# Second block's mixer: the Pool engine's convolution taps, and where the vector engine joins the fourth channel chunk's partial sums around the attention tail

A Trainium2 kernel in raw Bass, reviewed for correctness before it was run.

## The reference

~~~python
import jax, jax.numpy as jnp
from jax import lax
import numpy as np
D_MODEL = 1024
BATCH = 1
SEQ = 256
DEPTH = 2
CHUNK = 64
D_MIX = D_MODEL
POOL_WINDOWS = (2, 4, 8, 16)
N_POOL_GROUPS = len(POOL_WINDOWS)
D_POOL = D_MIX // 4
POOL_GC = D_POOL // N_POOL_GROUPS
D_SGU = D_MIX // 2
SGU_HEADS = 4
SGU_HD = D_SGU // SGU_HEADS
SGU_BLOCK = 128
D_CONV = D_MIX - D_POOL - D_SGU
CONV_W = 3
D_IN = D_POOL + 2 * D_SGU + 3 * D_CONV
SPLITS = (D_POOL, D_POOL + D_SGU, D_POOL + 2 * D_SGU, D_POOL + 2 * D_SGU + D_CONV, D_POOL + 2 * D_SGU + 2 * D_CONV)
D_FF = (7 * D_MODEL) // 2
N_EXPERTS = 8
TOP_K = 2
N_DENSE = (DEPTH + 1) // 2
N_MOE = DEPTH // 2
EPS = 1e-6
def rmsnorm(x, g):
    xf = x.astype(jnp.float32)
    y = xf * lax.rsqrt(jnp.mean(xf * xf, axis=-1, keepdims=True) + EPS)
    return (y * g.astype(jnp.float32)).astype(x.dtype)
def layernorm(x, g, b):
    xf = x.astype(jnp.float32)
    mu = jnp.mean(xf, axis=-1, keepdims=True)
    var = jnp.mean(jnp.square(xf - mu), axis=-1, keepdims=True)
    y = (xf - mu) * lax.rsqrt(var + EPS)
    return (y * g.astype(jnp.float32) + b.astype(jnp.float32)).astype(x.dtype)
def swiglu(h, w_gate, w_up, w_down):
    return (jax.nn.silu(h @ w_gate) * (h @ w_up)) @ w_down
def pool_mixer(a, pool_w, pool_scale):
    bsz, seq, _ = a.shape
    af = a.astype(jnp.float32).reshape(bsz, seq, N_POOL_GROUPS, POOL_GC)
    cs = jnp.cumsum(af, axis=1)
    pos = jnp.arange(seq)
    outs = []
    for g, w in enumerate(POOL_WINDOWS):
        c = cs[:, :, g]
        c_prev = jnp.pad(c, ((0, 0), (w, 0), (0, 0)))[:, :seq]
        count = jnp.minimum(pos + 1, w).astype(jnp.float32)[None, :, None]
        outs.append((c - c_prev) / count - af[:, :, g])
    d = jnp.stack(outs, axis=2).astype(a.dtype)
    y = jnp.einsum("bsgc,gcd->bsgd", d, pool_w)
    return y.reshape(bsz, seq, D_POOL) * pool_scale
def sgu_mixer(u, v, ln_g, ln_b, w_s, b_s):
    bsz, seq, _ = u.shape
    n_blk = seq // SGU_BLOCK
    vn = layernorm(v, ln_g, ln_b).reshape(bsz, n_blk, SGU_BLOCK, SGU_HEADS, SGU_HD)
    cid = jnp.arange(SGU_BLOCK) // CHUNK
    mask = (cid[:, None] >= cid[None, :]).astype(w_s.dtype)
    mixed = jnp.einsum("hij,bnjhc->bnihc", w_s * mask, vn) + b_s.T[None, None, :, :, None]
    return u * mixed.reshape(bsz, seq, D_SGU)
def short_conv_mixer(gb, gc, xc, conv_w):
    z = gc * xc
    zc = lax.conv_general_dilated(
        z, conv_w[:, None, :], window_strides=(1,), padding=[(CONV_W - 1, 0)],
        dimension_numbers=("NWC", "WIO", "NWC"), feature_group_count=D_CONV)
    return gb * zc
def token_mixer(h, w_in, pool_w, pool_scale, sgu_ln_g, sgu_ln_b, sgu_w, sgu_b, conv_w, group_g, w_out):
    p = h @ w_in
    a, u, v, gb, gc, xc = jnp.split(p, list(SPLITS), axis=-1)
    y_a = pool_mixer(a, pool_w, pool_scale)
    y_b = sgu_mixer(u, v, sgu_ln_g, sgu_ln_b, sgu_w, sgu_b)
    y_c = short_conv_mixer(gb, gc, xc, conv_w)
    y = jnp.concatenate([
        rmsnorm(y_a, group_g[:D_POOL]),
        rmsnorm(y_b, group_g[D_POOL:D_POOL + D_SGU]),
        rmsnorm(y_c, group_g[D_POOL + D_SGU:]),
    ], axis=-1)
    return y @ w_out
def moe_ffn(h, router_w, router_b, w_gate, w_up, w_down):
    bsz, seq, d = h.shape
    t = h.reshape(bsz * seq, d)
    logits = t.astype(jnp.float32) @ router_w.astype(jnp.float32) + router_b.astype(jnp.float32)
    top_v, top_i = lax.top_k(logits, TOP_K)
    gates = jax.nn.softmax(top_v, axis=-1)
    combine = jnp.sum(jax.nn.one_hot(top_i, N_EXPERTS, dtype=jnp.float32) * gates[..., None], axis=1)
    out = jnp.zeros((bsz * seq, d), jnp.float32)
    for e in range(N_EXPERTS):
        y_e = swiglu(t, w_gate[e], w_up[e], w_down[e])
        out = out + combine[:, e:e + 1] * y_e.astype(jnp.float32)
    return out.astype(h.dtype).reshape(bsz, seq, d)
def first_inputs(seed: int = 0) -> dict:
    key = jax.random.key(seed)
    ks = jax.random.split(key, 24)
    def nrm(k, shape, scale):
        return jax.random.normal(k, shape, jnp.float32) * scale
    return {
        "x": nrm(ks[0], (BATCH, SEQ, D_MODEL), 1.0),
        "norm1_g": 1.0 + nrm(ks[1], (DEPTH, D_MODEL), 0.05),
        "w_in": nrm(ks[2], (DEPTH, D_MODEL, D_IN), D_MODEL ** -0.5),
        "pool_w": nrm(ks[3], (DEPTH, N_POOL_GROUPS, POOL_GC, POOL_GC), POOL_GC ** -0.5),
        "pool_scale": 1.0 + nrm(ks[4], (DEPTH, D_POOL), 0.1),
        "sgu_ln_g": 1.0 + nrm(ks[5], (DEPTH, D_SGU), 0.05),
        "sgu_ln_b": nrm(ks[6], (DEPTH, D_SGU), 0.02),
        "sgu_w": nrm(ks[7], (DEPTH, SGU_HEADS, SGU_BLOCK, SGU_BLOCK), SGU_BLOCK ** -0.5),
        "sgu_b": 1.0 + nrm(ks[8], (DEPTH, SGU_HEADS, SGU_BLOCK), 0.05),
        "conv_w": nrm(ks[9], (DEPTH, CONV_W, D_CONV), CONV_W ** -0.5),
        "group_g": 1.0 + nrm(ks[10], (DEPTH, D_MIX), 0.05),
        "w_out": nrm(ks[11], (DEPTH, D_MIX, D_MODEL), D_MIX ** -0.5),
        "norm2_g": 1.0 + nrm(ks[12], (DEPTH, D_MODEL), 0.05),
        "ffn_w_gate": nrm(ks[13], (N_DENSE, D_MODEL, D_FF), D_MODEL ** -0.5),
        "ffn_w_up": nrm(ks[14], (N_DENSE, D_MODEL, D_FF), D_MODEL ** -0.5),
        "ffn_w_down": nrm(ks[15], (N_DENSE, D_FF, D_MODEL), D_FF ** -0.5),
        "router_w": nrm(ks[16], (N_MOE, D_MODEL, N_EXPERTS), D_MODEL ** -0.5),
        "router_b": nrm(ks[17], (N_MOE, N_EXPERTS), 0.01),
        "moe_w_gate": nrm(ks[18], (N_MOE, N_EXPERTS, D_MODEL, D_FF), D_MODEL ** -0.5),
        "moe_w_up": nrm(ks[19], (N_MOE, N_EXPERTS, D_MODEL, D_FF), D_MODEL ** -0.5),
        "moe_w_down": nrm(ks[20], (N_MOE, N_EXPERTS, D_FF, D_MODEL), D_FF ** -0.5),
        "final_g": 1.0 + nrm(ks[21], (D_MODEL,), 0.05),
    }
def first_block(x, norm1_g, w_in, pool_w, pool_scale, sgu_ln_g, sgu_ln_b, sgu_w, sgu_b, conv_w,
              group_g, w_out, norm2_g, ffn_w_gate, ffn_w_up, ffn_w_down, router_w, router_b,
              moe_w_gate, moe_w_up, moe_w_down, final_g):
    for l in range(DEPTH):
        h = rmsnorm(x, norm1_g[l])
        x = x + token_mixer(h, w_in[l], pool_w[l], pool_scale[l], sgu_ln_g[l], sgu_ln_b[l],
                            sgu_w[l], sgu_b[l], conv_w[l], group_g[l], w_out[l])
        h = rmsnorm(x, norm2_g[l])
        j = l // 2
        if l % 2 == 0:
            x = x + swiglu(h, ffn_w_gate[j], ffn_w_up[j], ffn_w_down[j])
        else:
            x = x + moe_ffn(h, router_w[j], router_b[j], moe_w_gate[j], moe_w_up[j], moe_w_down[j])
    return rmsnorm(x, final_g)
Q_BLOCK = 128
D_MIX_2 = D_MODEL
N_HEADS = 8
QK_NOPE = 64
QK_ROPE = 32
QK_DIM = QK_NOPE + QK_ROPE
V_DIM = 64
Q_LORA = 384
KV_LORA = 256
ATTN_W = N_HEADS * V_DIM
CONV_W_2 = D_MIX_2 - ATTN_W
CONV_K = 31
D_FF_2 = 2816
ROPE_THETA = 10000.0
IN_COLS = Q_LORA + KV_LORA + QK_ROPE + 2 * CONV_W_2
def rms_norm(x, g):
    xf = x.astype(jnp.float32)
    y = xf * lax.rsqrt(jnp.mean(xf * xf, axis=-1, keepdims=True) + EPS)
    return (y * g.astype(jnp.float32)).astype(x.dtype)
def layer_norm(x, g, b):
    xf = x.astype(jnp.float32)
    mu = jnp.mean(xf, axis=-1, keepdims=True)
    xc = xf - mu
    y = xc * lax.rsqrt(jnp.mean(xc * xc, axis=-1, keepdims=True) + EPS)
    return (y * g.astype(jnp.float32) + b.astype(jnp.float32)).astype(x.dtype)
def swiglu_2(x, w_gate, w_up, w_down):
    return (jax.nn.silu(x @ w_gate) * (x @ w_up)) @ w_down
def rope_tables(seq_len):
    pos = jnp.arange(seq_len, dtype=jnp.float32)
    inv_freq = 1.0 / (ROPE_THETA ** (jnp.arange(0, QK_ROPE, 2, dtype=jnp.float32) / QK_ROPE))
    ang = pos[:, None] * inv_freq[None, :]
    return jnp.cos(ang), jnp.sin(ang)
def apply_rope(x, cos, sin):
    xf = x.astype(jnp.float32)
    half = QK_ROPE // 2
    x1, x2 = xf[..., :half], xf[..., half:]
    c, s = cos[None, :, None, :], sin[None, :, None, :]
    out = jnp.concatenate([x1 * c - x2 * s, x1 * s + x2 * c], axis=-1)
    return out.astype(x.dtype)
def chunk_causal_attention(q, k, v):
    b, h, s, _ = q.shape
    scale = QK_DIM ** -0.5
    outs = []
    for i in range(s // Q_BLOCK):
        q0 = i * Q_BLOCK
        k_end = q0 + Q_BLOCK
        qs = q[:, :, q0:k_end]
        ks = k[:, :, :k_end]
        vs = v[:, :, :k_end]
        scores = jnp.einsum('bhqd,bhkd->bhqk', qs, ks).astype(jnp.float32) * scale
        q_chunk = (q0 + jnp.arange(Q_BLOCK)) // CHUNK
        k_chunk = jnp.arange(k_end) // CHUNK
        allowed = k_chunk[None, :] <= q_chunk[:, None]
        scores = jnp.where(allowed[None, None], scores, -1e30)
        probs = jax.nn.softmax(scores, axis=-1).astype(vs.dtype)
        outs.append(jnp.einsum('bhqk,bhkd->bqhd', probs, vs))
    out = jnp.concatenate(outs, axis=1)
    return out.reshape(b, s, h * V_DIM)
def mla_group(c_q_raw, c_kv_raw, k_pe_raw, q_lat_g, w_uq, kv_lat_g, w_ukv, q_g, k_g, cos, sin):
    b, s, _ = c_q_raw.shape
    q = (rms_norm(c_q_raw, q_lat_g) @ w_uq).reshape(b, s, N_HEADS, QK_DIM)
    kv = (rms_norm(c_kv_raw, kv_lat_g) @ w_ukv).reshape(b, s, N_HEADS, QK_NOPE + V_DIM)
    k_nope, v = kv[..., :QK_NOPE], kv[..., QK_NOPE:]
    k_pe = jnp.broadcast_to(k_pe_raw[:, :, None, :], (b, s, N_HEADS, QK_ROPE))
    k = jnp.concatenate([k_nope, k_pe], axis=-1)
    q = rms_norm(q, q_g)
    k = rms_norm(k, k_g)
    q = jnp.concatenate([q[..., :QK_NOPE], apply_rope(q[..., QK_NOPE:], cos, sin)], axis=-1)
    k = jnp.concatenate([k[..., :QK_NOPE], apply_rope(k[..., QK_NOPE:], cos, sin)], axis=-1)
    q = jnp.transpose(q, (0, 2, 1, 3))
    k = jnp.transpose(k, (0, 2, 1, 3))
    v = jnp.transpose(v, (0, 2, 1, 3))
    return chunk_causal_attention(q, k, v)
def conv_group(u_raw, conv_w, conv_b, ln_g, ln_b):
    a, g = u_raw[..., :CONV_W_2], u_raw[..., CONV_W_2:]
    u = a * jax.nn.sigmoid(g)
    y = lax.conv_general_dilated(
        u, conv_w[:, None, :].astype(u.dtype),
        window_strides=(1,), padding=[(CONV_K - 1, 0)],
        dimension_numbers=('NWC', 'WIO', 'NWC'),
        feature_group_count=CONV_W_2)
    y = y + conv_b
    return jax.nn.silu(layer_norm(y, ln_g, ln_b))
def second_inputs(seed: int = 0) -> dict:
    key = jax.random.key(seed)
    ks = jax.random.split(key, 24)
    L, D, F = DEPTH, D_MODEL, D_FF_2
    def w(k, shape, fan_in):
        return jax.random.normal(k, shape, jnp.float32) * (fan_in ** -0.5)
    def gain(k, shape):
        return 1.0 + 0.02 * jax.random.normal(k, shape, jnp.float32)
    def bias(k, shape):
        return 0.02 * jax.random.normal(k, shape, jnp.float32)
    return {
        "x": jax.random.normal(ks[0], (BATCH, SEQ, D), jnp.float32),
        "ffn1_norm": gain(ks[1], (L, D)),
        "ffn1_w_gate": w(ks[2], (L, D, F), D),
        "ffn1_w_up": w(ks[3], (L, D, F), D),
        "ffn1_w_down": w(ks[4], (L, F, D), F),
        "mix_norm": gain(ks[5], (L, D)),
        "w_in": w(ks[6], (L, D, IN_COLS), D),
        "q_latent_norm": gain(ks[7], (L, Q_LORA)),
        "w_uq": w(ks[8], (L, Q_LORA, N_HEADS * QK_DIM), Q_LORA),
        "kv_latent_norm": gain(ks[9], (L, KV_LORA)),
        "w_ukv": w(ks[10], (L, KV_LORA, N_HEADS * (QK_NOPE + V_DIM)), KV_LORA),
        "q_norm": gain(ks[11], (L, QK_DIM)),
        "k_norm": gain(ks[12], (L, QK_DIM)),
        "conv_w": w(ks[13], (L, CONV_K, CONV_W_2), CONV_K),
        "conv_b": bias(ks[14], (L, CONV_W_2)),
        "conv_ln_g": gain(ks[15], (L, CONV_W_2)),
        "conv_ln_b": bias(ks[16], (L, CONV_W_2)),
        "w_out": w(ks[17], (L, D_MIX_2, D), D_MIX_2),
        "ffn2_norm": gain(ks[18], (L, D)),
        "ffn2_w_gate": w(ks[19], (L, D, F), D),
        "ffn2_w_up": w(ks[20], (L, D, F), D),
        "ffn2_w_down": w(ks[21], (L, F, D), F),
        "post_norm": gain(ks[22], (L, D)),
    }
def second_block(x, ffn1_norm, ffn1_w_gate, ffn1_w_up, ffn1_w_down, mix_norm, w_in,
              q_latent_norm, w_uq, kv_latent_norm, w_ukv, q_norm, k_norm,
              conv_w, conv_b, conv_ln_g, conv_ln_b, w_out,
              ffn2_norm, ffn2_w_gate, ffn2_w_up, ffn2_w_down, post_norm):
    cos, sin = rope_tables(x.shape[1])
    o_kv = Q_LORA
    o_pe = Q_LORA + KV_LORA
    o_cv = Q_LORA + KV_LORA + QK_ROPE
    for l in range(DEPTH):
        x = x + 0.5 * swiglu_2(rms_norm(x, ffn1_norm[l]), ffn1_w_gate[l], ffn1_w_up[l], ffn1_w_down[l])
        h = rms_norm(x, mix_norm[l])
        p = h @ w_in[l]
        attn = mla_group(p[..., :o_kv], p[..., o_kv:o_pe], p[..., o_pe:o_cv],
                         q_latent_norm[l], w_uq[l], kv_latent_norm[l], w_ukv[l],
                         q_norm[l], k_norm[l], cos, sin)
        conv = conv_group(p[..., o_cv:], conv_w[l], conv_b[l], conv_ln_g[l], conv_ln_b[l])
        x = x + jnp.concatenate([attn, conv], axis=-1) @ w_out[l]
        x = x + 0.5 * swiglu_2(rms_norm(x, ffn2_norm[l]), ffn2_w_gate[l], ffn2_w_up[l], ffn2_w_down[l])
        x = rms_norm(x, post_norm[l])
    return x
def setup_inputs(seed=0):
    out = dict(first_inputs(seed))
    for name, value in second_inputs(seed + 1).items():
        if name != "x":
            out[name + "_2"] = value
    return out
def reference(
    x, norm1_g, w_in, pool_w, pool_scale, sgu_ln_g, sgu_ln_b, sgu_w, sgu_b, conv_w, group_g,
    w_out, norm2_g, ffn_w_gate, ffn_w_up, ffn_w_down, router_w, router_b, moe_w_gate, moe_w_up,
    moe_w_down, final_g, ffn1_norm_2, ffn1_w_gate_2, ffn1_w_up_2, ffn1_w_down_2, mix_norm_2,
    w_in_2, q_latent_norm_2, w_uq_2, kv_latent_norm_2, w_ukv_2, q_norm_2, k_norm_2, conv_w_2,
    conv_b_2, conv_ln_g_2, conv_ln_b_2, w_out_2, ffn2_norm_2, ffn2_w_gate_2, ffn2_w_up_2,
    ffn2_w_down_2, post_norm_2,
):
    x = first_block(
        x, norm1_g, w_in, pool_w, pool_scale, sgu_ln_g, sgu_ln_b, sgu_w, sgu_b, conv_w, group_g,
        w_out, norm2_g, ffn_w_gate, ffn_w_up, ffn_w_down, router_w, router_b, moe_w_gate,
        moe_w_up, moe_w_down, final_g,
    )
    return second_block(
        x, ffn1_norm_2, ffn1_w_gate_2, ffn1_w_up_2, ffn1_w_down_2, mix_norm_2, w_in_2,
        q_latent_norm_2, w_uq_2, kv_latent_norm_2, w_ukv_2, q_norm_2, k_norm_2, conv_w_2,
        conv_b_2, conv_ln_g_2, conv_ln_b_2, w_out_2, ffn2_norm_2, ffn2_w_gate_2, ffn2_w_up_2,
        ffn2_w_down_2, post_norm_2,
    )
_drawn_inputs = setup_inputs
def setup_inputs(seed=0):
    import zlib
    import numpy as np
    out = dict(_drawn_inputs(seed))
    spreads = {}
    factors = {'sgu_ln_b': 2.846,
     'router_b': 3.614,
     'ffn1_norm_2': 4.349,
     'mix_norm_2': 4.208,
     'q_latent_norm_2': 8.0,
     'kv_latent_norm_2': 8.0,
     'q_norm_2': 8.0,
     'k_norm_2': 8.0,
     'conv_ln_g_2': 4.111,
     'conv_ln_b_2': 4.411,
     'ffn2_norm_2': 5.109}
    for name, (base, spread) in spreads.items():
        noise = np.random.default_rng([zlib.crc32(name.encode()), seed]).standard_normal(out[name].shape)
        drawn = base * np.exp(spread * noise) if base else spread * noise
        out[name] = __import__('jax').numpy.asarray(drawn.astype(out[name].dtype))
    for name, factor in factors.items():
        out[name] = (out[name] * factor).astype(out[name].dtype)
    return out
~~~

## The kernel before

This version passed the check below.

Parts that the change does not touch are left out, as marked.

~~~python
from contextlib import ExitStack
import numpy as np
import concourse.bass as bass
from concourse import mybir
F32 = mybir.dt.float32
F32R = mybir.dt.float32r
I32 = mybir.dt.int32
ACT = mybir.ActivationFunctionType
ALU = mybir.AluOpType
AX = mybir.AxisListType.X
P = 128
T = 256
TT = T // P
D = 1024
KD = D // P
F1 = 3584
F2 = 2816
FW = 256
NE = 8
PIECE = KD * FW
RING = 6
HRING = 3
EPS = 1e-6
DP, DS, DC = 256, 512, 256
WINDOWS = (2, 4, 8, 16)
PAD = 16
SH = 4
CW = 3
NH, QK, NOPE, ROPE, VD = 8, 96, 64, 32, 64
QL, KVL = 384, 256
CK = 31
CK_V = 15
CK_B = 8
CK_P = 26
CPAD = CK - 1
TOKW = QL + KVL + ROPE
NEG = -1e30
SCALE = float(QK) ** -0.5
THETA = 10000.0
STEPS1 = F1 // FW
WIDE = 2 * FW
STEPSW = F1 // WIDE
# ... lines 43 to 48 left out
CONV_A, CONV_G = QL + KVL + ROPE, QL + KVL + ROPE + 512
# ... lines 50 to 53 left out
GATED = (0, 1, 2, 9)
# ... lines 55 to 88 left out
def chan_rows():
# ... lines 90 to 100 left out
    for l in range(2):
# ... lines 102 to 108 left out
        put(0, ("sb", l), "sgu_b", l, SH)
        put(1 + l, ("cw2", l), "conv_w_2", l, CK * 4)
    return rows
def build(nc, A, rope, hide, g_rows, y_rows, out):
    stages = plan()
    with ExitStack() as ctx:
        def sb(name, shape, dt=F32):
            return ctx.enter_context(nc.sbuf_tensor(name, shape, dt))
        def sem(name):
            return ctx.enter_context(nc.semaphore(name))
# ... lines 119 to 125 left out
        diag = nc.alloc_sbuf_tensor_at("diag", [P, CK_P - CK_V, P], F32, offset=nc.sbuf_base)
        ptap = nc.alloc_sbuf_tensor_at("ptap", [P, 2, T], F32, offset=nc.sbuf_base + 4 * (CK_P - CK_V) * P)
        part = sb("part", [P, 2, T])
        gsum = sb("gsum", [P, 2, T])
# ... lines 130 to 146 left out
        rbc = sb("rbc", [P, T])
        rbc2 = sb("rbc2", [P, T])
        junk = sb("junk", [P, TT, D], mybir.dt.bfloat16)
        ropet = sb("ropet", [P, TT, ROPE])
# ... lines 151 to 194 left out
        ARENA = 53 * 1024
# ... lines 196 to 239 left out
        upad = s3("upad", [P, 4, CPAD + T])
        acc = s3("acc", [P, 4, T])
        at_p = base + s3.at
        latsq = nc.alloc_sbuf_tensor_at("latsq", [P, 5, T], F32, offset=at_p)
# ... lines 244 to 259 left out
        banks = ctx.enter_context(nc.psum_tensor("banks", [P, 8, 512], F32))
        bank = [banks[:, i, :] for i in range(8)]
        DOWN = (2, 3, 4, 5)
        GATE, UP, TURNED_H = 0, 1, 7
        GATE2, UP2 = 0, 6
        LAST_BANKS = (6, 7, 4, 5)
        TURN = (6, 7, 2, 4)
        R_BANK = 5
# ... lines 268 to 312 left out
        E = {}
# ... lines 314 to 349 left out
        HALVES = ((0, 0), (0, 1), (1, 0), (1, 1))
# ... lines 351 to 355 left out
        V_BANKS, U_BANKS = (0, 1), (6, 7)
        EDGES, MIDDLE = (0, 1, 6, 7), (2, 3, 4, 5)
        KV_BANKS = ((0, 2), (1, 3))
        Q_BANKS = ((4, 6), (7, 5))
        QT_BANKS = (6, 7, 2, 3)
        GATE_BANKS = (0, 1, 3, 4)
        KEYS = QK + 2
        Y_BANKS = (4, 0, 1, 5)
        CAT_BANKS, C_BANKS = (4, 0), (6, 1)
# ... lines 365 to 380 left out
        SPILL = dict(kind="moe", layer=0, n=STEPSW, B=RING, S=1)
# ... lines 382 to 617 left out
        def act_last_norm(act):
            nc.scalar.preload_act_table(ACT.Sqrt)
            M = len(real)
# ... lines 621 to 758 left out
        def act_mix2(act, st):
# ... lines 760 to 766 left out
            def gated(c):
                act.wait_ge(ev("gate_out"), 8 * l + 2 * c + 1)
                nc.scalar.activation(acc[:, c, :], acc[:, c, :], ACT.Sigmoid).then_inc(ev("gate_act"), 1)
                first_tap(c)
            def gated_tanh(c):
                act.wait_ge(ev("gate_out"), 8 * l + 2 * c + 1)
                nc.scalar.activation(acc[:, c, :], acc[:, c, :], ACT.Tanh, scale=0.5).then_inc(ev("gate_act"), 1)
            def first_tap(c):
                act.wait_ge(ev("gate_out"), 8 * l + 2 * c + 2)
                nc.scalar.activation(acc[:, c, :], upad[:, c, 0:T], ACT.Identity, scale=col(("cw2", l), c),
                                     bias=col(("cb", l), c)).then_inc(ev("gate_act"), 1)
            for c in range(3):
# ... lines 779 to 888 left out
            for b in range(2):
                act.wait_ge(ev("cat_turned"), 4 * l + 3 + b)
                for i in range(2):
                    c = 2 * b + i
                    nc.scalar.activation(acc[:, c, :], bank[b][:, i * T:i * T + T], ACT.Silu,
                                         scale=col(("clg", l), c), bias=col(("clb", l), c)).then_inc(achain, 1)
                act.wait_ge(achain, 4 * l + 2 * b + 2)
                nc.scalar.copy(xh[:, 4 + 2 * b:6 + 2 * b, :], acc[:, 2 * b:2 * b + 2, :]).then_inc(ev("cath_out"), 1)
            act_hi(act, main, B + 13, 0)
        @block.scalar
# ... lines 899 to 1366 left out
        def pe_mix2(pe, st):
# ... lines 1368 to 1499 left out
            def turn_att():
                pe.wait_ge(ev("att_ready"), 2 * l + 2)
                pe_turn(pe, xn, (None, 0), range(2, 4), ev("cat_turned"))
                for t in range(TT):
                    for c in range(4):
                        mm = pe.transpose(bank[C_BANKS[t]][:, c * P:c * P + P], acc[:, c, t * P:t * P + P], ident[:, :])
                mm.then_inc(ev("c_turned"), 1)
            def turn_c():
# ... lines 1508 to 1575 left out
        def _(pool):
# ... lines 1577 to 1603 left out
                (lng[:], A["sgu_ln_g"][0].partition_broadcast(P)),
                (lnb[:], A["sgu_ln_b"][0].partition_broadcast(P)),
                (psc[:], A["pool_scale"][0].partition_broadcast(P)),
                (qkg[:, :, 0, :], A["q_norm_2"].partition_broadcast(P)),
                (qkg[:, :, 1, :], A["k_norm_2"].partition_broadcast(P)),
                (routw[:], A["router_w"][0].rearrange("(k p) e -> p k e", p=P)),
                (routb[:], A["router_b"][0].partition_broadcast(P)),
            ]
            assert len(small) == N_SMALL
            pool.wait_ge(main.raw_full[1], 16)
            for r in range(2):
                for l in range(2):
                    pool.dma_start(poolw[64 * r:64 * r + 64, l, :, 64 * r:64 * r + 64],
                                  A["pool_w"][l, r::2].rearrange("c i o -> i c o")).then_inc(ev("poolw_in"), 16)
            for dst, src in small:
                pool.dma_start(dst, src).then_inc(ev("small_in"), 16)
            pool.dma_start(wsT[:], A["sgu_turned"]).then_inc(ev("ws_in"), 16)
            pool.wait_ge(ev("y_raw"), 2)
            for dst, name in ((lng, "sgu_ln_g"), (lnb, "sgu_ln_b"), (psc, "pool_scale")):
                pool.dma_start(dst[:], A[name][1].partition_broadcast(P)).then_inc(ev("small1_in"), 16)
            pool.wait_ge(ev("const_vec"), 1)
            pool.wait_ge(ev("ws_in"), 16)
            for rows, r in [(g_rows, r) for r in range(1, NE)] + [(y_rows, r) for r in range(NE - 1, NE + 1)]:
                for h in range(2):
                    pool.dma_start(rows[r * P:r * P + P, h * 512:h * 512 + 512],
                                   zeros[:, :].bitcast(F32)).then_inc(ev("ws_in"), 16)
            load_gain(0)
            pool.wait_ge(ev("moe_xg"), TT)
            load_gain(1)
            pool.wait_ge(ev("rows_known"), 1)
            pool.wait_ge(ev("ws_in"), 16 + 16 * 2 * (NE + 1))
            for t in range(TT):
                pool.wait_ge(ev("h2h_out"), TT + t + 1)
                for k in range(2):
                    pool.indirect_dma_start(g_rows[:, :], bass.IndirectOffsetOnAxis(row_of[:, k, t:t + 1], 0), xn[:, t, :],
                                            None, bounds_check=NE * P - 1,
                                            oob_is_err=False).then_inc(ev("rows_moved"), 16)
            pool.wait_ge(ev("rows_moved"), 16 * 2 * TT)
            pool.wait_ge(ev("y_stored"), 16 * NE)
            moe = next(st for st in stages if st["kind"] == "moe")
            for k in range(2):
                for t in range(TT):
                    pool.wait_ge(main.multiplied, moe["B"] + 6 * (STEPSW * (NE - 1) + 1 + TT * k + t))
                    pool.indirect_dma_start(yg[:, k, t, :], None, y_rows[:, :],
                                            bass.IndirectOffsetOnAxis(row_of[:, k, t:t + 1], 0)).then_inc(ev("rows_moved"), 16)
            for l in range(2):
                pool.wait_ge(ev("xg_done"), TT * (l + 1))
                load_gain(2 + l)
                st = next(st for st in stages if st["kind"] == "mix2" and st["layer"] == l)
                pool.wait_ge(x_done, 4 * st["M"])
                for k in range(CK_V, CK_P):
                    g.tensor_scalar(diag[:, k - CK_V, :], ident[:, :], col(("cw2", l), 4 * k + 3), None,
                                    ALU.mult).then_inc(ev("diag_made"), 1)
                pool.wait_ge(main.multiplied, st["B"] + 9)
                pool.dma_start(qkT[QK:KEYS, :, :], hide).then_inc(ev("mask_in"), 16)
                pool.wait_ge(ev("gate_out"), 8 * (l + 1))
                for k in range(CK_P, CK):
                    link(g.tensor_scalar(ptap[:, k > CK_P, :], upad[:, 3, k:k + T], col(("cw2", l), 4 * k + 3), None,
                                         ALU.mult))
                    if k > CK_P:
                        link(g.tensor_tensor(ptap[:, 0, :], ptap[:, 0, :], ptap[:, 1, :], ALU.add))
                g.tensor_copy(ptap[:, 1, 0:1], ptap[:, 0, 0:1]).then_inc(ev("pool_taps"), 1)
        @block.vector
        def _(dve):
            v = nc.vector
            count = [0]
            def note(ins):
                count[0] += 1
                ins.then_inc(chain, 1)
            def settle():
                dve.wait_ge(chain, count[0])
            def link(ins):
                note(ins)
                settle()
            marks = [0]
            def mark(s, inc=1):
                v.memset(touch[:, marks[0]:marks[0] + 1], 0.0).then_inc(s, inc)
                marks[0] += 1
            def lo_piece(S, c, i, n=PIECE):
                dve.wait_ge(S.hi_done, split_no(S, c) + 1 + 6 * i)
                v.tensor_tensor(lo[:, c % RING, 0:n], raw[:, c % RING, 0:n], hi[:, hslot(S, c), 0:n].bitcast(F32),
                                ALU.subtract).then_inc(S.lo_done, 1)
            def lo_half(c, n):
                dve.wait_ge(main.hi_done, split_no(main, c) + 1)
                ks = [w[:].rearrange("p (k s c) -> p k s c", k=KD, s=2)[:, :, n, :]
                      for w in (lo[:, c % RING, 0:PIECE], raw[:, c % RING, 0:PIECE], hi[:, hslot(main, c), 0:PIECE])]
                v.tensor_tensor(ks[0], ks[1], ks[2].bitcast(F32),
                                ALU.subtract).then_inc(main.lo_done if n else ev("lo_first"), 1)
            def lo_part(c, n):
                ks = slice(n * PIECE // 2, (n + 1) * PIECE // 2)
                dve.wait_ge(main.hi_done, split_no(main, c) + 1)
                v.tensor_tensor(lo[:, c % RING, ks], raw[:, c % RING, ks], hi[:, hslot(main, c), ks].bitcast(F32),
                                ALU.subtract).then_inc(main.lo_done if n else ev("lo_half"), 1)
            def hidden(S, c, i, t):
                dve.wait_ge(S.sg_done, t + 1)
                dve.wait_ge(S.multiplied, c + 4 + 6 * i)
                dve.wait_ge(S.hl_done, t)
                v.tensor_tensor(flat(hf), flat(sg), bank[UP][:, :], ALU.mult).then_inc(S.hf_done, 1)
            def rest_h(S, t, high=hh, low=hl):
                dve.wait_ge(S.hh_done, t + 1)
                v.tensor_tensor(flat(low), turned_h(), flat(high).bitcast(F32), ALU.subtract).then_inc(S.hl_done, 1)
            def wide_of(S, st, e):
                B, S0, i0 = st["B"], st["S"] + st["n"] * e, st["n"] * e
                def step(j, m, q, adds=None, two=None, four=None):
                    c, r = wide_at(B, m), wide_rows_at(B, m - 1)
                    for n in range(4):
                        lo_piece(S, c + n, i0 + q)
                        if n == 1 and two:
                            two()
                    if four:
                        four()
                    if adds:
                        for b in range(3):
                            adds(b)
                    lo_piece(S, r, i0 + q)
                    rest_h(S, S0 + j - 1)
                    lo_piece(S, r + 1, i0 + q)
                    hidden(S, c, i0 + q, S0 + j)
                    if adds:
                        adds(3)
                return step
            def gate_sum(f):
                dve.wait_ge(part_done, 2 * f + 1)
                v.tensor_tensor(gsum[:, :, :], both(GATE2), part[:, :, :], ALU.add).then_inc(gsum_made, 1)
            def ffn(st):
# ... lines 1729 to 1771 left out
                rest(0)
                settle()
                in_steps(dve, n, step)
            def turned_rest_x(M, chunks):
# ... lines 1776 to 1849 left out
            def last_norm(n):
                M = len(real)
# ... lines 1852 to 1871 left out
            def mix1(st):
# ... lines 1873 to 1878 left out
                note(v.tensor_tensor(apad[:, :, PAD:], bank[1][:, :].rearrange("p (c t) -> p c t", c=2), rbc_over(2),
                                     ALU.mult))
                link(v.tensor_tensor(rbc2[:, :], rbc[:, :], rbc[:, :], ALU.mult))
                N = PAD + T
                link(v.tensor_tensor(w2[:, :, 1:N], apad[:, :, 1:N], apad[:, :, 0:N - 1], ALU.add))
# ... lines 1884 to 1886 left out
                for g, wsum in enumerate((w2, w4, w8, w16)):
                    pr, c = slice(g % 2 * 64, g % 2 * 64 + 64), g // 2
                    note(v.tensor_tensor(dT[pr, c, :], wsum[pr, c, PAD:N], invc[pr, c, :], ALU.mult))
                settle()
                v.tensor_tensor(dT[:, :, :], dT[:, :, :], apad[:, :, PAD:N], ALU.subtract).then_inc(ev("group_in"), 1)
                lo_piece(main, B + 4, 0)
                dve.wait_ge(main.multiplied, B + 3)
                link(v.tensor_tensor(gcT[:, :, :], bank[7][:, :].rearrange("p (c t) -> p c t", c=2),
                                     rbc2[:, :].unsqueeze(1).to_broadcast([P, 2, T]), ALU.mult))
                link(v.tensor_tensor(zpad[:, :, CW - 1:], gcT[:, :, :], bank[2][:, :].rearrange(
                    "p (c t) -> p c t", c=2), ALU.mult))
                for c in range(2):
                    note(v.tensor_scalar(zc[:, c, :], zpad[:, c, 0:T], col(("cw", l), c), None, ALU.mult))
                settle()
                for k in range(1, CW):
                    for c in range(2):
                        ins = v.scalar_tensor_tensor(zc[:, c, :], zpad[:, c, k:k + T], col(("cw", l), 2 * k + c),
                                                     zc[:, c, :], ALU.mult, ALU.add)
                        note(ins)
                    settle()
                mark(ev("group_in"))
                lo_piece(main, B + 5, 0)
# ... lines 1909 to 1938 left out
                for t in range(TT):
                    note(v.bn_stats(bns[:, t, 0, :], bank[V_BANKS[t]][:, :]))
                settle()
                for t in range(TT):
                    note(v.bn_aggr(bna[:, t, :], bns[:, t, 0, :]))
                settle()
                link(v.tensor_tensor(rstd[:, 4:6], rstd[:, 0:2], rstd[:, 0:2], ALU.mult))
                v.tensor_tensor(rstd[:, 4:6], rstd[:, 4:6], bna[:, :, 1], ALU.mult).then_inc(ev("v_var"), 1)
# ... lines 1947 to 1950 left out
                for t in range(TT):
                    note(v.tensor_scalar(vn[:, t, :], bank[V_BANKS[t]][:, :], bna[:, t, 0:1], rstd[:, 2 + t:3 + t],
                                         ALU.subtract, ALU.mult))
                settle()
                for t in range(TT):
                    note(v.tensor_tensor(vn[:, t, :], vn[:, t, :], lng[:, :], ALU.mult))
                settle()
                for t in range(TT):
                    v.tensor_tensor(vn[:, t, :], vn[:, t, :], lnb[:, :], ALU.add).then_inc(ev("vn_out"), 1)
# ... lines 1960 to 1975 left out
            def router(st):
                note(v.memset(rank[:], -1.0))
                dve.wait_ge(ev("logit_out"), 2)
                for t in range(TT):
                    note(v.scalar_tensor_tensor(logit[:, t, :], bank[1][:, t * NE:t * NE + NE], rstd[:, t:t + 1],
                                                routb[:, :], ALU.mult, ALU.add))
                settle()
                mine = logit[:, :, :].unsqueeze(3).to_broadcast([P, TT, NE, NE])
                other = logit[:, :, :].unsqueeze(2).to_broadcast([P, TT, NE, NE])
# ... lines 1985 to 1987 left out
                note(v.tensor_tensor(b1, other, mine, ALU.is_gt))
                settle()
                link(v.tensor_tensor(b2, b2, earlier[:, :, :].unsqueeze(1).to_broadcast([P, TT, NE, NE]), ALU.mult))
                link(v.tensor_tensor(b1, b1, b2, ALU.add))
# ... lines 1992 to 2004 left out
                for t in range(TT):
                    note(v.scalar_tensor_tensor(rank[:, t, 0, 0:NE], bank[7][:, t * NE:t * NE + NE], 1.0, sel[:, t, :],
                                                ALU.add, ALU.mult))
                settle()
                for t in range(TT):
                    note(v.tensor_scalar(rank[:, t, 1, 0:NE], rank[:, t, 0, 0:NE], -1.0 - P, None, ALU.add))
                settle()
                for t in range(TT):
                    note(v.tensor_scalar(rank[:, t, 0, 0:NE], rank[:, t, 0, 0:NE], -1.0, None, ALU.add))
                settle()
                pick_of(main, 0, 0)
                dve.wait_ge(ev("total_out"), 1)
# ... lines 2017 to 2019 left out
            def gate_values():
# ... lines 2021 to 2024 left out
                for t in range(TT):
                    note(v.tensor_scalar(gates[:, t, :], gates[:, t, :], rden[:, t:t + 1], None, ALU.mult))
                settle()
            def rows_of():
                at, fits = big[:, :, 0:NE], big[:, :, NE:2 * NE]
                note(v.tensor_tensor(at, rank[:, :, 0, 0:NE], first_row[:, :].unsqueeze(1).to_broadcast([P, TT, NE]),
                                     ALU.add))
                note(v.tensor_scalar(fits, rank[:, :, 0, 0:NE], float(P), None, ALU.is_lt))
                settle()
                link(v.tensor_tensor(at, at, fits, ALU.mult))
                for k in range(2):
                    for n, of in enumerate((at, gates[:, :, :])):
                        part_of = big2[:, :, (2 * k + n) * NE:(2 * k + n + 1) * NE]
                        note(v.scalar_tensor_tensor(part_of, place[:, :, :], float(k), of, ALU.is_equal, ALU.mult))
                settle()
                for k in range(2):
                    for n, of in enumerate((row_sum, gate_of)):
                        note(v.tensor_reduce(of[:, k, :], big2[:, :, (2 * k + n) * NE:(2 * k + n + 1) * NE], AX, ALU.add))
                settle()
                v.tensor_scalar(row_of[:, :, :], row_sum[:, :, :], float(NE * P), None, ALU.add).then_inc(ev("rows_known"), 1)
            def pick_of(S, pass_, e):
# ... lines 2046 to 2058 left out
            def experts(S, st, pass_):
# ... lines 2060 to 2078 left out
                def add_rows(k, t):
                    if not (k or t):
                        dve.wait_ge(ev("rows_moved"), 2 * 16 * 2 * TT)
                    elif t == 0:
                        settle()
                    note(v.scalar_tensor_tensor(x[:, t, :], yg[:, k, t, :], gate_of[:, k, t:t + 1], x[:, t, :],
                                                ALU.mult, ALU.add))
# ... lines 2086 to 2137 left out
            def last_results(done):
                settle()
                for b in range(2):
                    dve.wait_ge(main.yh_done, 2 * NE - 1 + b)
# ... lines 2142 to 2148 left out
            def mix2(st):
# ... lines 2150 to 2153 left out
                for g, n in enumerate((QL, KVL)):
                    note(v.scalar_tensor_tensor(r2t[:, g, :], rstd[:, 0:2], 1.0 / n, rstd[:, 0:2], ALU.mult, ALU.mult))
                done, tap_at, ready, end = [1, 1, 1, 1, CK_B], [0] * 5, [0, 1, 2], (CK, CK, CK, CK_B, CK_V)
                def conv(n, chunks):
                    for _ in range(n):
                        left = [c for c in chunks if done[c] < end[c]]
# ... lines 2160 to 2163 left out
                        if c == 4:
                            if k == CK_B:
                                note(v.tensor_scalar(rbc2[:, :], upad[:, 3, k:k + T], col(("cw2", l), 4 * k + 3), None,
                                                     ALU.mult))
                            else:
                                dve.wait_ge(chain, tap_at[c])
                                note(v.scalar_tensor_tensor(rbc2[:, :], upad[:, 3, k:k + T], col(("cw2", l), 4 * k + 3),
                                                            rbc2[:, :], ALU.mult, ALU.add))
                            done[c], tap_at[c] = k + 1, count[0]
                            continue
                        if k == 1:
                            dve.wait_ge(ev("gate_act"), 8 * l + 2 * c + 2)
                        else:
                            dve.wait_ge(chain, tap_at[c])
                        note(v.scalar_tensor_tensor(acc[:, c, :], upad[:, c, k:k + T], col(("cw2", l), 4 * k + c),
                                                    acc[:, c, :], ALU.mult, ALU.add))
                        done[c], tap_at[c] = k + 1, count[0]
                def soft(ins):
                    note(ins)
                    n = count[0]
                    conv(1, ready)
                    dve.wait_ge(chain, n)
                def gate(c):
                    dve.wait_ge(main.multiplied, B + GATED[c] + 1)
                    v.tensor_tensor(acc[:, c, :], bank[GATE_BANKS[c]][:, 0:T], rbc[:, :],
                                    ALU.mult).then_inc(ev("gate_out"), 1)
                def value(c):
                    v.tensor_tensor(upad[:, c, CPAD:], acc[:, c, :], bank[GATE_BANKS[c]][:, T:2 * T],
                                    ALU.mult).then_inc(ev("gate_out"), 1)
                def gated(c):
                    gate(c)
                    conv(2, range(c))
                    dve.wait_ge(ev("gate_act"), 8 * l + 2 * c + 1)
                    link(v.tensor_tensor(acc[:, c, :], acc[:, c, :], rbc[:, :], ALU.mult))
                    value(c)
                def gate_turned(c):
                    dve.wait_ge(ev("gate3_mm"), l + 1)
                    v.tensor_tensor(acc[:, c, :], bank[GATE_BANKS[c]][:, 0:T], rbc[:, :],
                                    ALU.mult).then_inc(ev("gate_out"), 1)
                def gated_tanh(c):
                    dve.wait_ge(ev("gate_act"), 8 * l + 2 * c + 1)
                    note(v.scalar_tensor_tensor(acc[:, c, :], acc[:, c, :], 1.0, rbc[:, :], ALU.add, ALU.mult))
                    n = count[0]
                    conv(2, ready)
                    dve.wait_ge(chain, n)
                    dve.wait_ge(main.multiplied, B + GATED[c] + 1)
                    v.scalar_tensor_tensor(upad[:, c, CPAD:], acc[:, c, :], 0.5, bank[R_BANK][:, T:2 * T],
                                           ALU.mult, ALU.mult).then_inc(ev("gate_out"), 1)
                lo_piece(main, B + 2, 0)
# ... lines 2213 to 2217 left out
                gated(0)
                conv(9, (0,))
                gated(1)
                conv(9, (0, 1))
                gated(2)
                conv(24, ready)
                lo_piece(main, B + 9, 0)
                conv(16, ready)
                def k_out(n):
                    h, t = HALVES[n]
# ... lines 2228 to 2231 left out
                for n in range(2):
                    k_out(n)
                    conv(2, ready)
                dve.wait_ge(ev("lat_stat"), l + 1)
                stat = bank[R_BANK][:, T:T + 8].rearrange("p (g t x) -> p g t x", g=2, t=2)[:, :, :, 0]
# ... lines 2237 to 2256 left out
                note(v.tensor_tensor(lats2[:], lats[:], lats[:], ALU.mult))
                settle()
                note(v.tensor_tensor(ka, krt[:, 0], krt[:, 1], ALU.subtract))
                note(v.tensor_tensor(kb, krt[:, 2], krt[:, 3], ALU.add))
# ... lines 2261 to 2270 left out
                for t in range(TT):
                    ks = qk[:, t, NH:2 * NH, 0:NOPE]
                    note(v.tensor_tensor(ks, ks, rks[:, t, :].unsqueeze(2).to_broadcast([P, NH, NOPE]), ALU.mult))
                    ins = v.tensor_tensor(qk[:, t, NH:2 * NH, NOPE:QK], kpe[:, t, :].unsqueeze(1).to_broadcast(
                        [P, NH, ROPE]), hrstd[:, 1, t, :].unsqueeze(2).to_broadcast([P, NH, ROPE]), ALU.mult)
                    if t == 0:
                        note(ins)
                settle()
                ins.then_inc(ev("k_ready"), 1)
                for h in range(2):
                    dve.wait_ge(ev("q_out"), 4 * l + 2 * h + 2)
                    hs = slice(4 * h, 4 * h + 4)
                    xa, xb = qk[:, :, hs, NOPE:NOPE + half], qk[:, :, hs, NOPE + half:QK]
                    for n, a in enumerate((xa, xb, xa, xb)):
                        note(v.tensor_tensor(rt[:, n, :, hs, :], a, qrope[:, n, :, :].unsqueeze(2).to_broadcast(
                            [P, TT, 4, half]), ALU.mult))
                    settle()
                    v.tensor_tensor(xa, rt[:, 0, :, hs, :], rt[:, 1, :, hs, :], ALU.subtract)
                    ins = v.tensor_tensor(xb, rt[:, 2, :, hs, :], rt[:, 3, :, hs, :], ALU.add)
                    if h == 0:
                        conv(3, ready)
                ins.then_inc(ev("q_ready"), 1)
                dve.wait_ge(ev("head_sq"), 8 * (l + 1))
                v.tensor_tensor(hvar[:, 0], sums[:, 0], lats2[:, 0, :].unsqueeze(2).to_broadcast([P, TT, NH]),
                                ALU.mult).then_inc(ev("mix2_var"), 1)
                conv(4, ready)
                dve.wait_ge(ev("mix2_std"), 4 * l + 3)
                soft(v.reciprocal(hrstd[:, 0].rearrange("p t h -> p (t h)"), hstd[:, 0].rearrange("p t h -> p (t h)")))
                soft(v.tensor_tensor(hrstd[:, 0], hrstd[:, 0], lats[:, 0, :].unsqueeze(2).to_broadcast([P, TT, NH]),
                                     ALU.mult))
                note(v.tensor_scalar(prq[:], hrstd[:, 0], SCALE, None, ALU.mult))
                note(v.tensor_scalar(mrq[:], hrstd[:, 0], -SCALE, None, ALU.mult))
                settle()
                conv(3, ready)
                def att_half(n):
                    hs = slice(4 * n, 4 * n + 4)
                    dve.wait_ge(ev("att_out"), 8 * l + 4 * n + 4)
                    link(v.reciprocal(rsum[:, :, hs], psum_p[:, :].rearrange("p (t h) -> p t h", t=TT)[:, :, hs]))
                    v.tensor_tensor(xn[:, :, T * n:T * n + T].rearrange("p t (h d) -> p t h d", h=4),
                                    bank[6 + n][:, :].rearrange("p (t h d) -> p t h d", t=TT, h=4),
                                    rsum[:, :, hs].unsqueeze(3).to_broadcast([P, TT, 4, VD]),
                                    ALU.mult).then_inc(ev("att_ready"), 1)
                for h in range(NH):
                    dve.wait_ge(ev("score_out"), 8 * l + h + 1)
                    b = bank[h % 2]
                    note(v.tensor_reduce(nmax[:, 2 * h:2 * h + 1], b[:, 0:P], AX, ALU.max))
                    note(v.tensor_reduce(nmax[:, 2 * h + 1:2 * h + 2], b[:, P:3 * P], AX, ALU.max))
                    settle()
                    v.tensor_tensor(negm[:, 2 * h:2 * h + 2], nmax[:, 2 * h:2 * h + 2], mrq[:, :, h],
                                    ALU.mult).then_inc(ev("neg_max"), 1)
                    if h == 1:
                        gate_turned(3)
                    if h == 2:
                        gated_tanh(3)
                    if h == 3:
                        dve.wait_ge(ev("gate_out"), 8 * (l + 1))
                        ready.extend((3, 4))
                    if h == 7:
                        att_half(0)
                    conv((0, 4, 0, 4, 4, 1, 4, 4)[h], ready)
                    if h == 5:
                        lo_piece(main, B + 10, 0)
                def cat_rest(b, src, to):
                    dve.wait_ge(ev("cath_out"), 4 * l + b + 1)
                    v.tensor_tensor(xl[:, to:to + 2, :], src, xh[:, to:to + 2, :].bitcast(F32),
                                    ALU.subtract).then_inc(ev("catl_out"), 1)
                def att_rest(b):
                    cat_rest(b, bank[CAT_BANKS[b]][:, :].rearrange("p (c t) -> p c t", c=2), 2 * b)
                conv(200, ready)
                settle()
                link(v.tensor_tensor(rbc2[:, :], rbc2[:, :], acc[:, 3, :], ALU.add))
                dve.wait_ge(ev("pool_taps"), l + 1)
                link(v.tensor_tensor(rbc2[:, :], rbc2[:, :], ptap[:, 0, :], ALU.add))
                dve.wait_ge(ev("conv_mm"), l + 1)
                link(v.tensor_tensor(acc[:, 3, :], rbc2[:, :], bank[R_BANK][:, 0:T], ALU.add))
                att_rest(0)
                att_half(1)
                lo_piece(main, B + 11, 0)
                dve.wait_ge(ev("c_turned"), l + 1)
                for t in range(TT):
                    note(v.bn_stats(bns[:, t, 0, :], bank[C_BANKS[t]][:, :]))
                settle()
                note(v.bn_aggr(bna[:, 0, :], bns[:, 0, 0, :]))
                v.bn_aggr(bna[:, 1, :], bns[:, 1, 0, :]).then_inc(ev("mix2_var"), 1)
                att_rest(1)
                dve.wait_ge(ev("mix2_std"), 4 * l + 4)
                link(v.reciprocal(rstd[:, 2:4], std[:, 2:4]))
                for t in range(TT):
                    ins = v.tensor_scalar(xn[:, t, 512:1024], bank[C_BANKS[t]][:, :], bna[:, t, 0:1], rstd[:, 2 + t:3 + t],
                                          ALU.subtract, ALU.mult)
                ins.then_inc(ev("c_ready"), 1)
                lo_piece(main, B + 12, 0)
                for b in range(2):
                    cat_rest(2 + b, acc[:, 2 * b:2 * b + 2, :], 4 + 2 * b)
                lo_piece(main, B + 13, 0)
                lo_piece(main, B + MIX2_PIECES, 0)
                join(st, 1.0, B + MIX2_PIECES)
            def constants():
                v.memset(zeros[:].bitcast(F32), 0.0).then_inc(ev("const_vec"), 1)
                v.memset(eps[:, :], EPS).then_inc(ev("const_vec"), 1)
                for s, n in ((again.hi_done, RING), (again.lo_done, RING), (again.multiplied, RING),
                             (again.sg_done, 1), (again.hf_done, 1), (again.hh_done, 1), (again.hl_done, 1),
                             (again.added, 1), (main.added, 1), (ev("y_stored"), 16)):
                    mark(s, n)
                for s in range(RING):
                    mark(again.raw_full[s], 16)
                dve.wait_ge(ev("const_pool"), 1)
                for g, w in enumerate(WINDOWS):
                    pr, c = slice(g % 2 * 64, g % 2 * 64 + 64), g // 2
                    note(v.tensor_scalar(invc[pr, c, :], invc[pr, c, :], float(w), None, ALU.min))
                settle()
                link(v.reciprocal(invc[:], invc[:]))
            def later_constants():
                for st in real:
                    if post_before(st):
                        a, b = col(("gain", st["M"]), 0, KD), col(("post", post_before(st)["layer"]), 0, KD)
                        link(v.tensor_tensor(a, a, b, ALU.mult))
                note(v.tensor_tensor(fold[:, :], ident[0:2 * NE, 0:NE], ident[0:2 * NE, NE:2 * NE], ALU.add))
                mark(ev("const_vec"))
                dve.wait_ge(ev("ws_in"), 16)
                v.memset(wsT[64:P, :, :, 0:64].rearrange("p l h i -> p (l h) i"), 0.0).then_inc(ev("const_vec"), 1)
                dve.wait_ge(ev("const_vec"), N_VEC)
            constants()
            for n, done in enumerate((ev("hi_half"), main.hi_done)):
                dve.wait_ge(done, 1)
                ks = slice(n * PIECE // 2, (n + 1) * PIECE // 2)
                v.tensor_tensor(lo[:, 0, ks], raw[:, 0, ks], hi[:, 0, ks].bitcast(F32),
                                ALU.subtract).then_inc(main.lo_done if n else ev("lo_half"), 1)
                turned_rest_x(0, range(4 * n, 4 * n + 4))
            lo_piece(main, 1, 0)
            dve.wait_ge(ev("const_pool"), N_POOL)
            for st in real:
                k = st["kind"]
                norm(st)
                if k == "mix1":
                    if st["layer"] == 1:
# ... lines 2407 to 2431 left out
N_SMALL = 8
N_POOL = 5
N_VEC = 4
NAMES = [
# ... lines 2436 to 2482 left out
def kernel(**inputs):
# ... lines 2484 to 2487 left out
    for name, a in laid_out(inputs).items():
        arrays[f"in_{name}"] = a
        A[name] = nc.dram_tensor(f"in_{name}", a.shape, mybir.dt.from_np(a.dtype), kind="ExternalInput").ap()
    arrays["rope_table"] = rope_tables()
    rope = nc.dram_tensor("rope_table", (T, ROPE), F32, kind="ExternalInput").ap()
    arrays["mask_rows"] = mask_rows()
    hide = nc.dram_tensor("mask_rows", (2, 2 * NH, T), F32, kind="ExternalInput").ap()
    out = nc.dram_tensor("out", (1, T, D), F32, kind="ExternalOutput").ap()
    y_rows = nc.dram_tensor("y_rows", ((NE + 1) * P, D), F32, kind="Internal").ap()
    g_rows = nc.dram_tensor("g_rows", (NE * P, D), F32, kind="Internal").ap()
# ... lines 2498 to 2500 left out
~~~

## The change

The fourth channel chunk of the 31-tap convolution is summed in four parts: `acc[:, 3]` and `rbc2` on the vector engine, `ptap` on Pool, and diagonal matmuls in `bank[R_BANK]`. The change joins the first three parts during the last head's softmax work, so that only the PSUM part remains for the tail. The tail then takes the rest term of the first attention half before it waits for the matmul part. On Pool, the last tap addition carries the `pool_taps` signal itself, which removes a settling wait and a one-column copy.

~~~diff
--- before.py
+++ after.py
@@ -1660,10 +1660,12 @@
                 for k in range(CK_P, CK):
                     link(g.tensor_scalar(ptap[:, k > CK_P, :], upad[:, 3, k:k + T], col(("cw2", l), 4 * k + 3), None,
                                          ALU.mult))
                     if k > CK_P:
-                        link(g.tensor_tensor(ptap[:, 0, :], ptap[:, 0, :], ptap[:, 1, :], ALU.add))
-                g.tensor_copy(ptap[:, 1, 0:1], ptap[:, 0, 0:1]).then_inc(ev("pool_taps"), 1)
+                        ins = g.tensor_tensor(ptap[:, 0, :], ptap[:, 0, :], ptap[:, 1, :], ALU.add)
+                        if k < CK - 1:
+                            link(ins)
+                ins.then_inc(ev("pool_taps"), 1)
         @block.vector
         def _(dve):
             v = nc.vector
             count = [0]
@@ -2327,24 +2329,24 @@
                         ready.extend((3, 4))
                     if h == 7:
                         att_half(0)
                     conv((0, 4, 0, 4, 4, 1, 4, 4)[h], ready)
+                    if h == 7:
+                        settle()
+                        link(v.tensor_tensor(rbc2[:, :], rbc2[:, :], acc[:, 3, :], ALU.add))
+                        dve.wait_ge(ev("pool_taps"), l + 1)
+                        link(v.tensor_tensor(rbc2[:, :], rbc2[:, :], ptap[:, 0, :], ALU.add))
                     if h == 5:
                         lo_piece(main, B + 10, 0)
                 def cat_rest(b, src, to):
                     dve.wait_ge(ev("cath_out"), 4 * l + b + 1)
                     v.tensor_tensor(xl[:, to:to + 2, :], src, xh[:, to:to + 2, :].bitcast(F32),
                                     ALU.subtract).then_inc(ev("catl_out"), 1)
                 def att_rest(b):
                     cat_rest(b, bank[CAT_BANKS[b]][:, :].rearrange("p (c t) -> p c t", c=2), 2 * b)
-                conv(200, ready)
-                settle()
-                link(v.tensor_tensor(rbc2[:, :], rbc2[:, :], acc[:, 3, :], ALU.add))
-                dve.wait_ge(ev("pool_taps"), l + 1)
-                link(v.tensor_tensor(rbc2[:, :], rbc2[:, :], ptap[:, 0, :], ALU.add))
+                att_rest(0)
                 dve.wait_ge(ev("conv_mm"), l + 1)
                 link(v.tensor_tensor(acc[:, 3, :], rbc2[:, :], bank[R_BANK][:, 0:T], ALU.add))
-                att_rest(0)
                 att_half(1)
                 lo_piece(main, B + 11, 0)
                 dve.wait_ge(ev("c_turned"), l + 1)
                 for t in range(TT):
~~~

## The check

The check is the build for the chip, then a run in the instruction-level simulator with its race detector on. The run must end, and the outputs must be finite and agree with the reference within bounds. The ways it can end:

A. it passes
B. a data race: two accesses to the same memory (SBUF, PSUM or DRAM) that nothing orders, a PSUM bank conflict among them
C. a semaphore race: a wait that different increments can meet, or an increment or clear that is not ordered with a wait and can change what the wait sees
D. deadlock or hang: instructions wait on each other for ever, whether the build finds the cycle, the simulator stops, or the run times out
E. NaN or inf turns up in an output or on the way
F. wrong values: finite, but they differ from the reference by more than the check allows
G. a read of memory that was never written or still holds another tile's data, or an access out of bounds
H. the build refuses the kernel: no space, an operand or instruction that the hardware rules do not allow, or a check of the builder such as low-precision accumulation
I. the chip stops the program with an error

## The review, before the run

**Tap count, since `conv(200, ready)` is gone.** This is the place to trust least.
- Chunks 0 to 2 need 30 taps each. Chunk 3 needs 7 (1 to 7) and index 4 needs 7 (8 to 14). The total is 104.
- Visible slots before the head loop are 9 + 2 + 9 + 2 + 24 + 16 + 4 + 3 + 4 + 2 (two `soft`) + 3 = 78. `gated(0)` contributes none, because its range is empty.
- The loop adds 4 at h=1 and 2 in `gated_tanh(3)`, which makes 84 slots for the 90 taps of chunks 0 to 2.
- `ready.extend((3, 4))` runs at h=3 before that trip's `conv`. The slots from h=3 on are 4+4+1+4+4 = 17, against 14 taps for indices 3 and 4.
- Everything is therefore done by the end of h=7 if the omitted lines issue at least three taps. Those lines cover the latent and key statistics (`mix2_std` counts 4l+1 and 4l+2), and probably `k_out(2)` and `k_out(3)`. The visible query section alone issues twelve in the same pattern, so three is very likely met and the removed call emitted nothing. If it is not met, the result is finite but wrong.

**Pool chain.** k runs 26 to 30. The additions at 27, 28 and 29 are linked, so the next `tensor_scalar` into `ptap[:, 1]` cannot overtake its reader. The addition at 30 is not counted on the chain and takes `pool_taps`, one increment per layer against `dve.wait_ge(ev("pool_taps"), l + 1)`. No instruction receives two increments. By the Trainium skill's GPSIMD engine reference, a Pool instruction completes only when all eight cores have, so the signal covers both the read of `ptap[:, 1]` and the write of `ptap[:, 0]`.

**Reuse of `ptap`.** It overlays later allocations and is rewritten in layer 1. Pool's layer 1 waits (`xg_done`, `x_done`, `gate_out`) follow the vector engine's read, as before.

**`rbc2` and `acc[:, 3]`.** `settle()` at h=7 covers every noted tap. Both additions are linked, and the order of summation is unchanged. `acc[:, 3]` is finished by a linked add before `att_half(1)` raises `att_ready`. `turn_att` waits for `2 * l + 2` of that before it transposes `acc`, so PE still sees final data for all four chunks.

**Deadlock.** `att_rest(0)` waits for `cath_out` 4l+1, which comes from `cat_turned` and then from `att_half(0)`, already issued at h=7. The operations it now precedes are the `conv_mm` wait and an add that signals only the vector chain. The old order had `conv_mm` before `att_rest(0)`, so `conv_mm` cannot depend on it. The Pool taps need `gate_out` 8(l+1), which is reached at h=2.

**Bank 5.** `catl_out` 4l+1 used to imply that `bank[R_BANK][:, 0:T]` had been read, and no longer does. An early output matmul into bank 5 would collide with that read.
- The output phase can start early only in bank 4. Bank 0 receives the second attention half, bank 1 receives the transposed convolution, and the Silu later reads banks 0 and 1 after `turn_c`.
- An output scheme that opens all four banks must therefore follow `turn_c`, if banks 0 and 1 are among them.
- With one 256-column piece per bank, which fits the piece size, bank 5 belongs to B+13. That piece's high part is made by `act_hi(act, main, B + 13, 0)`, after the Silu copies.
- Both cases follow `c_ready`, and hence the bank 5 read. The PE schedule is omitted, so a small doubt stays.

**`xl[:, 0:2]` and bank 4 in `att_rest(0)`.** The path PE, `cat_turned`, ACT, `cath_out`, vector engine orders both the bank read and the overwrite of `xl` after earlier PE reads.

**Shapes, dtypes and space.** No operand, allocation or access pattern is new.

A 0.88, B 0.04, C 0.01, D 0.015, E 0.005, F 0.035, G 0.005, H 0.005, I 0.005
Forecast: A.

## The result

The version failed with a data race.

~~~text
PsumBankConflict: PSUM bank conflict (core 0): PE WRITE(banks) and the earlier DVE READ(banks) both use PSUM bank 5, partitions 0-31, and nothing orders them: the earlier instruction is DVE instruction #1231 and engine PE is only synchronized with DVE instructions through #1230. Two engines may not access one 2048-byte PSUM bank within the same 32-partition quadrant at the same time, reads included and whether or not their bytes overlap (here partitions 0-127 on DVE and 0-127 on PE): the bank is one single-ported RAM per partition and the hardware does not arbitrate. On trn2 the NEFF runs to completion and NRT reports TRAINIUM_NC_ERROR_TYPE_PSUM_COLLISION (NRT_EXEC_COMPLETED_WITH_ERR, code 1004), a colliding read can return corrupted data and a colliding Activation or DVE write is mostly dropped; measured for every pairing of a PE write, an Activation read or write and a DVE read or write in one block, clean across quadrants and across banks. Order the two with a semaphore wait, or put them on different banks. (neuron-cc's scheduler fences such pairs, in a pass concourse does not run; Tile serializes the accesses to each PSUM bank.)
Prior Instruction I-12502 : DVE TensorTensor wait:S[conv_mm]>=1 out=[dt.float32@acc_86_set+768:[[1024, 128], [1, 256]]] in=[dt.float32@rbc2_set:[[256, 128], [1, 256]], dt.float32@banks_set+2560:[[4096, 128], [1, 256]]] op=AluOpType.add  update:S[chain]++1
Current Instruction I-8103 :  PE Matmult out=[dt.float32@banks_set+2560:[[4096, 128], [1, 512]]] in=[dt.float32r@hi_set+2560:[[6144, 128], [1, 512]], dt.float32r@xhl_set+128:[[4096, 128], [1, 128]]] start_tensor_calc=True stop_tensor_calc=False tile_size=(128, 128) tile_position=(0, 0) 
~~~

## The repair

A later version passed the same check. Against the failing version:

~~~diff
--- before.py
+++ after.py
@@ -2337,21 +2337,21 @@
                         link(v.tensor_tensor(rbc2[:, :], rbc2[:, :], ptap[:, 0, :], ALU.add))
                     if h == 5:
                         lo_piece(main, B + 10, 0)
                 def cat_rest(b, src, to):
                     dve.wait_ge(ev("cath_out"), 4 * l + b + 1)
                     v.tensor_tensor(xl[:, to:to + 2, :], src, xh[:, to:to + 2, :].bitcast(F32),
                                     ALU.subtract).then_inc(ev("catl_out"), 1)
                 def att_rest(b):
                     cat_rest(b, bank[CAT_BANKS[b]][:, :].rearrange("p (c t) -> p c t", c=2), 2 * b)
-                att_rest(0)
                 dve.wait_ge(ev("conv_mm"), l + 1)
                 link(v.tensor_tensor(acc[:, 3, :], rbc2[:, :], bank[R_BANK][:, 0:T], ALU.add))
+                att_rest(0)
                 att_half(1)
                 lo_piece(main, B + 11, 0)
                 dve.wait_ge(ev("c_turned"), l + 1)
                 for t in range(TT):
                     note(v.bn_stats(bns[:, t, 0, :], bank[C_BANKS[t]][:, :]))
                 settle()
                 note(v.bn_aggr(bna[:, 0, :], bns[:, 0, 0, :]))
                 v.bn_aggr(bna[:, 1, :], bns[:, 1, 0, :]).then_inc(ev("mix2_var"), 1)
                 att_rest(1)
~~~

## Why

**What went wrong.** The change moved `att_rest(0)` in front of the add that reads the convolution's PSUM part:

`att_rest(0)`
`dve.wait_ge(ev("conv_mm"), l + 1)`
`link(v.tensor_tensor(acc[:, 3, :], rbc2[:, :], bank[R_BANK][:, 0:T], ALU.add))`

Before the change the add came first. It is a `link`, so the vector engine waited on `chain` for its completion before it issued `att_rest(0)`. The increment `.then_inc(ev("catl_out"), 1)` in `cat_rest` therefore also proved that bank 5 had been read. After the move it still proves that bank 4 was read and `xl[:, 0:2]` written, but no longer that bank 5 was read.

**Reading the message.**
- The prior instruction reads `banks_set+2560` with a row of 4096. 2560 / 512 = 5, which is `R_BANK`, and 256 columns are `0:T`. It writes `acc_86_set+768`, and 768 / 256 = 3, so it is the chunk 3 add. `S[conv_mm]>=1` places it in layer 0.
- The current instruction writes all 512 columns of the same bank with `start_tensor_calc=True`. Its stationary operand, `xhl_set+128` with 128 columns, fits chunk 0, tokens 128 to 255. Its moving operand is 512 columns wide and starts at 2560 = 2048 + 512, which is 512 into a slot of `PIECE` = 2048 elements and fits the second column half.
- `DOWN = (2, 3, 4, 5)` has bank 5 as its fourth entry. Second token half and second column half is the fourth of four groups, which fits.

So PE opens an output group in bank 5. It is synchronized with the vector engine "through #1230", and the add is #1231. The vector instruction directly before the add in code order is the subtract of `att_rest(0)`, so #1230 fits that subtract and `catl_out` fits the semaphore. `c_ready` comes from a later vector instruction, so this matmul had not waited for it. `conv_mm` orders PE's convolution matmuls before the add; it does not order the add before PE's next write.

**The repair.** It moves the one line `att_rest(0)` back behind the linked add. The `catl_out` increment is then again issued only after the bank 5 read has completed, and PE's wait covers both banks. This restores a real ordering and does not merely silence the check.

The rest of the change has nothing to do with the fault, since the repaired version keeps it and passed: the Pool tap addition carrying `pool_taps`, the two `rbc2` additions moved into the `h == 7` trip, and the removal of `conv(200, ready)`.

**Not settled.** PE's output schedule is not printed, so the exact wait that gave "#1230", and which other output banks open at that point, are inferred. A separate signal from the add that PE waits on before its bank 5 group would be another cure (not run).

## On a chip

It can do harm on a chip: the Trainium skill's PSUM page states that a PE write and a vector read of one bank and quadrant at the same time raise `PSUM_COLLISION` (status 1004) and that the read mostly returns wrong data. A matmul that ran ahead of the add would also overwrite the convolution sums in columns `0:T`, because it starts a new group there. Whether the two would meet in time on a chip is shown by no run.

## The review in hindsight

The review found the lost ordering and named the collision: "`catl_out` 4l+1 used to imply that `bank[R_BANK][:, 0:T]` had been read, and no longer does." It then closed the point wrongly and left B at 0.04.

The wrong step was "The output phase can start early only in bank 4." The reason given occupies banks 0 and 1, not bank 5. "An output scheme that opens all four banks must therefore follow `turn_c`" holds only for a scheme that uses banks 0 and 1, and `DOWN = (2, 3, 4, 5)` holds neither; the review did not consider a scheme that opens bank 5 early. `DOWN`, `CAT_BANKS` and `C_BANKS` point to all four output banks, 2 to 5, as free of the transposes in `turn_att` and `turn_c` once `att_rest(0)` and the add have read banks 4 and 5.

The alternative, "one 256-column piece per bank, which fits the piece size", was a guess. `w_out` makes four pieces, and `catl_out` comes in four lots of two chunks. The vector engine interleaves the pieces B+10 to B+13 with those lots. That fits pieces of two chunks by 1024 columns better, so that the first lot alone can feed every output bank, and the reported 512-column operand agrees. PE's schedule was omitted, so certainty was out of reach, but an unclosed hazard with a named bank deserved far more weight.

## What to carry to other kernels

When a signalling instruction moves earlier on its engine, list every earlier access its semaphore used to cover, not only the one it is named for. For each PSUM bank among them, find the next access by another engine, reads included, and the wait that now orders it. Guard by bank and quadrant, as the PSUM page says, and remember that a producer's signal to the reader does not protect the reader from the producer's next write. If the schedule of that next access is not in view, keep the hazard open.
